# A change to a kernel

A Trainium2 kernel in raw Bass. Each change is traced through the code before it is run; then its result is given, and at the end why.

## The inputs

From the reference program:

~~~python
D_MODEL = 2048
BATCH = 1
SEQ = 256
DEPTH = 1
ATTN_HEADS = 16
ATTN_HEAD_DIM = 128
ATTN_W = ATTN_HEADS * ATTN_HEAD_DIM
SSM_HEADS = 32
SSM_HEAD_DIM = 64
SSM_W = SSM_HEADS * SSM_HEAD_DIM
MIX_W = ATTN_W + SSM_W
SSM_GROUPS = 8
SSM_HEADS_PER_GROUP = SSM_HEADS // SSM_GROUPS
SSM_STATE = 128
CONV_WIDTH = 5
CONV_DIM = SSM_W + 2 * SSM_GROUPS * SSM_STATE
CHUNK = 128
IN_W = 3 * ATTN_W + SSM_W + CONV_DIM + 2 * SSM_HEADS
DILATED_PATTERNS = ((128, 1), (512, 4), (2048, 16))
BLK = 64
NUM_BUCKETS = 32
MAX_DISTANCE = 1024
NEG_INF = -1e30
D_FF = 4 * D_MODEL
EPS = 1e-6
kernel_name = "hybrid_dilated_attn_ssd_block"
_drawn_inputs = setup_inputs
def setup_inputs(seed: int = 0) -> dict:
    key = jax.random.key(seed)
    ks = jax.random.split(key, 20)
    f32 = jnp.float32
    nrm = lambda k, shape, s: jax.random.normal(k, shape, f32) * s
    dt0 = jnp.exp(jax.random.uniform(ks[8], (DEPTH, 2, SSM_HEADS), f32,
                                     math.log(1e-3), math.log(1e-1)))
    return {
        "x": nrm(ks[0], (BATCH, SEQ, D_MODEL), 1.0),
        "norm_mix_g": 1.0 + nrm(ks[1], (DEPTH, D_MODEL), 0.02),
        "w_in": nrm(ks[2], (DEPTH, D_MODEL, IN_W), D_MODEL ** -0.5),
        "q_norm_g": 1.0 + nrm(ks[3], (DEPTH, ATTN_HEAD_DIM), 0.02),
        "k_norm_g": 1.0 + nrm(ks[4], (DEPTH, ATTN_HEAD_DIM), 0.02),
        "rel_bias": nrm(ks[5], (NUM_BUCKETS, ATTN_HEADS), 0.5),
        "conv_w": nrm(ks[6], (DEPTH, CONV_WIDTH, CONV_DIM), CONV_WIDTH ** -0.5),
        "conv_b": nrm(ks[7], (DEPTH, CONV_DIM), 0.01),
        "dt_bias": dt0 + jnp.log(-jnp.expm1(-dt0)),
        "a_log": jnp.log(jax.random.uniform(ks[9], (DEPTH, 2, SSM_HEADS), f32, 1.0, 16.0)),
        "d_skip": 1.0 + nrm(ks[10], (DEPTH, SSM_HEADS), 0.1),
        "ssd_norm_g": 1.0 + nrm(ks[11], (DEPTH, SSM_W), 0.02),
        "w_out": nrm(ks[12], (DEPTH, MIX_W, D_MODEL), MIX_W ** -0.5),
        "norm_mlp_g": 1.0 + nrm(ks[13], (DEPTH, D_MODEL), 0.02),
        "w_up": nrm(ks[14], (DEPTH, D_MODEL, D_FF), D_MODEL ** -0.5),
        "w_down": nrm(ks[15], (DEPTH, D_FF, D_MODEL), D_FF ** -0.5),
    }
def setup_inputs(seed=0):
    import zlib
    import numpy as np
    out = dict(_drawn_inputs(seed))
    spreads = {}
    factors = {'norm_mix_g': 2.921,
     'q_norm_g': 8.0,
     'k_norm_g': 8.0,
     'conv_b': 5.512,
     'ssd_norm_g': 4.533,
     'norm_mlp_g': 3.404}
    for name, (base, spread) in spreads.items():
        noise = np.random.default_rng([zlib.crc32(name.encode()), seed]).standard_normal(out[name].shape)
        drawn = base * np.exp(spread * noise) if base else spread * noise
        out[name] = __import__('jax').numpy.asarray(drawn.astype(out[name].dtype))
    for name, factor in factors.items():
        out[name] = (out[name] * factor).astype(out[name].dtype)
    return out
~~~

## The kernel

This version passes the check below. Parts that the changes do not touch are left out, as marked.

~~~python
import math
from contextlib import ExitStack
import numpy as np
import concourse.bass as bass
from concourse import mybir
P = 128
SEQ, D_MODEL, D_FF = 256, 2048, 8192
HEADS, HEAD_DIM = 16, 128
SSM_HEADS, SSM_DIM, GROUPS = 32, 64, 8
PER_GROUP = SSM_HEADS // GROUPS
CONV_DIM = 4096
TAPS = 5
# ... lines 13 to 38 left out
                         * np.float32(nb - max_exact)).astype(np.int32)
    return (rel > 0) * nb + np.where(n < max_exact, n, np.minimum(large, nb - 1))
def bias_constants():
    rel = np.arange(512) - (SEQ - 1)
    table = np.zeros((BUCKETS + 1, 512), np.float32)
    table[t5_bucket(rel), np.arange(512)] = 1.0
    count = sum(((np.abs(rel) <= window // 2) & (rel % step == 0)).astype(int) for window, step in PATTERNS)
    table[BUCKETS] = np.where(count > 0, np.log(np.maximum(count, 1)), -1e30)
    return table
def build(nc, x, norm_mix_g, w_in, q_norm_g, k_norm_g, rel_bias, conv_w, conv_b, dt_bias, a_log,
          d_skip, ssd_norm_g, w_out, norm_mlp_g, w_up, w_down, bias_table, out):
    f32, f32r = mybir.dt.float32, mybir.dt.float32r
    ALU, ACT, AX = mybir.AluOpType, mybir.ActivationFunctionType, mybir.AxisListType
    ds = bass.ds
    ctx = ExitStack()
    w_in_v = w_in[0].rearrange("(t p) n -> p t n", p=P)
    w_out_v = w_out[0].rearrange("(t p) n -> p t n", p=P)
    w_up_v = w_up[0].rearrange("(t p) n -> p t n", p=P)
    w_down_v = w_down[0].rearrange("(t p) n -> p t n", p=P)
    x_v = x[0].rearrange("(t p) (n c) -> p t n c", p=P, c=UNIT)
    out_v = out[0].rearrange("(t p) (n c) -> p t n c", p=P, c=UNIT)
    rel_rows = nc.dram_tensor("rel_rows", [HEADS, 512], f32).ap()
    rel_tiles = nc.dram_tensor("rel_tiles", [P, HEADS, ROW], f32).ap()
    decay_rows = nc.dram_tensor("decay_rows", [64, SEQ], f32).ap()
    with ctx:
        words = (nc.sbuf_usable_end - nc.sbuf_base - 64) // 32 * 8
        ctx.enter_context(nc.sbuf_tensor("arena", [P, words], f32))
        end = nc.sbuf_base
        top = [end - 4 * words]
        def place(name, shape, dt=f32, at=None):
            size = 4 * int(np.prod(shape[1:]))
            offset = top[0] if at is None else at
            if at is None:
                top[0] += (size + 31) // 32 * 32
                assert top[0] <= end, (name, top[0], end)
            return nc.alloc_sbuf_tensor_at(name, shape, dt, offset=offset)
        act_base = top[0]
        actT_hi = place("actT_hi", [P, KT, SEQ], f32r)
        actT_lo = place("actT_lo", [P, KT, SEQ], f32r)
        xres = place("xres", [P, 4, TT, UNIT], f32, at=act_base)
        cat_base = top[0]
        cat_hi = place("cat_hi", [P, 2 * KT, SEQ], f32r)
        cat_lo = place("cat_lo", [P, 2 * KT, SEQ], f32r)
        hid_hi = place("hid_hi", [P, KT, SEQ], f32r, at=cat_base)
        hid_lo = place("hid_lo", [P, KT, SEQ], f32r, at=cat_base + KT * SEQ * 4)
        raw = [place(f"raw{j}", [P, KC, UNIT]) for j in range(CH)]
        w_hi = [place(f"w_hi{j}", [P, KC, UNIT], f32r) for j in range(RING)]
# ... lines 86 to 91 stand in the diff
        small = place("small", [P, 48])
        halfneg = place("halfneg", [P, 8])
        dskip = place("dskip", [P, 16])
        dskip_all = place("dskip_all", [P, SSM_HEADS])
        tokp = place("tokp", [P, 5, 64])
        phase = top[0]
        x_in = place("x_in", [P, TT, D_MODEL], at=cat_base)
        junk = place("junk", [P, D_MODEL], at=cat_base + 16384)
        rowsA = place("rowsA", [P, P], at=cat_base + 24576)
        rowsB = place("rowsB", [114, P], at=cat_base + 25088)
        relw = place("relw", [BUCKETS + 1, HEADS], at=cat_base + 25600)
        reltab = place("reltab", [BUCKETS + 1, 512], at=cat_base + 25664)
        relout = place("relout", [HEADS, 512], at=cat_base + 27712)
        junk2 = place("junk2", [P, D_MODEL], at=phase + 16384)
        rs_row = place("rs_row", [P, SEQ], at=phase + 24576)
        rs_diag = place("rs_diag", [P, TT, P], at=phase + 25600)
        xg = [place(f"xg{i}", [P, KC, SEQ], at=phase + 2048 * i) for i in range(2)]
        ssd = [cat_base, cat_base + 16384, cat_base + 32768, cat_base + 32768 + 16384]
        def at_of(cursor, size):
            offset = cursor[0]
            cursor[0] += size
            return offset
        lo1 = [cat_base + 32768]
        dt_raw = place("dt_raw", [P, KT, 64], at=at_of(lo1, 4096))
# ... lines 116 to 121 stand in the diff
        xtok = place("xtok", [P, TT, SEQ], at=at_of(lo2, 2048))
        mean_sq = place("mean_sq", [P, SEQ], at=at_of(lo2, 1024))
# ... lines 124 to 129 stand in the diff
        cbm = place("cbm", [P, 6, P], at=at_of(hi1, 3072))
        mix = [place(f"mix{i}", [P, 6, P], at=at_of(hi1, 3072)) for i in range(PER_GROUP)]
        decay = place("decay", [P, 2, PER_GROUP, SEQ], at=at_of(hi1, 8192))
# ... lines 133 to 139 stand in the diff
        lo4 = [cat_base + 32768 + 16384]
        dtv = {n: place("dt_" + n, [64, SEQ], at=at_of(lo4, 1024))
               for n in ("v", "e", "r", "z", "z2", "p", "soft", "a")}
        prefix = place("prefix", [64, TT, P + 1], at=at_of(lo4, 1088))
        dt_rows = place("dt_rows", [64, 5, P], at=at_of(lo4, 2560))
        dtcol = place("dtcol", [64, 8], at=at_of(lo4, 64))
        one_row = place("one_row", [64, P], at=at_of(lo4, 512))
        qk_n = [place(n, [P, TT, UNIT], at=cat_base + 32768 * i + 12288) for i, n in enumerate(("q_n", "k_n"))]
        att = [phase]
        sq_tmp = place("sq_tmp", [P, TT, UNIT], at=at_of(att, 4096))
        v_hi, v_lo = (place(n, [P, TT, UNIT], f32r, at=at_of(att, 4096)) for n in ("v_hi", "v_lo"))
        qkT_hi, qkT_lo = (place(n, [P, 4, 2, SEQ], f32r, at=at_of(att, 8192)) for n in ("qkT_hi", "qkT_lo"))
        bias_t = [place(f"bias_t{i}", [P, ROW], at=at_of(att, 4 * ROW)) for i in range(2)]
        prob = [place(f"prob{i}", [P, TT, SEQ], at=at_of(att, 2048)) for i in range(2)]
        pT_hi, pT_lo = (place(n, [P, TT, SEQ], f32r, at=at_of(att, 2048)) for n in ("pT_hi", "pT_lo"))
        soft = place("soft", [P, 2, 4, TT], at=at_of(att, 64))
        qk_s = small[:, 8:32].rearrange("p (a h) -> p a h", a=3)
        assert att[0] <= end
        mlp = [phase + 4096]
        acc = place("acc", [P, 4, TT, UNIT], at=at_of(mlp, 16384))
        sq_junk = place("sq_junk", [P, UNIT], at=at_of(mlp, 2048))
        relu_t = place("relu_t", [P, 4, SEQ], at=at_of(mlp, 4096))
        relu_sq = place("relu_sq", [P, 4, SEQ], at=at_of(mlp, 4096))
        ssum = place("ssum", [P, TT, 4], at=at_of(mlp, 32))
        inv_ms = place("inv_ms", [P, 3, TT], at=at_of(mlp, 32))
        assert mlp[0] <= end
        psum = ctx.enter_context(nc.psum_tensor("psum", [P, 8, UNIT], f32))
        M0, M1 = psum[:, 6, :], psum[:, 7, :]
        def bank_pair(n):
            return psum[:, 2 * n:2 * n + 2, :]
        def tiles(n):
            return bank_pair(n).rearrange("p b (t s) -> p (b t) s", t=2)
        def sem(name):
            return ctx.enter_context(nc.semaphore(name))
# ... lines 174 to 180 stand in the diff
        x_sq, x_sq_dve, x_ms, x_rs, rs_diagonal, rs_spread, rs_row_in = (sem(n) for n in (
            "x_sq", "x_sq_dve", "x_ms", "x_rs", "rs_diagonal", "rs_spread", "rs_row_in"))
        params_t, params_ready, rel_done, rel_copied, rel_stored = (sem(n) for n in (
            "params_t", "params_ready", "rel_done", "rel_copied", "rel_stored"))
        xt_done, xg_ready, xh_ready, xl_ready = (sem(n) for n in ("xt_done", "xg_ready", "xh_ready", "xl_ready"))
        dt_hi_ready, dt_lo_ready, dt_done, dt_act, dt_step, dt_tok, decay_stored = (sem(n) for n in (
            "dt_hi_ready", "dt_lo_ready", "dt_done", "dt_act", "dt_step", "dt_tok", "decay_stored"))
        m0_free, m1_free = sem("m0_free"), sem("m1_free")
        xbc_in, conv_step, conv_tanh, xbc_ready = (sem(n) for n in (
            "xbc_in", "conv_step", "conv_tanh", "xbc_ready"))
        decay_in = sem("decay_in")
        args_ready, decays_ready, scaled, mix_ready, y_done = (sem(n) for n in (
            "args_ready", "decays_ready", "scaled", "mix_ready", "y_done"))
        x_transposed, xtok_ready, cb_done, cb_masked = (sem(n) for n in (
            "x_transposed", "xtok_ready", "cb_done", "cb_masked"))
        gated, gate_squared, norm_summed, ln_ready, rn_ready, newton_step, normed, ssd_hi, ssd_lo = (sem(n) for n in (
            "gated", "gate_squared", "norm_summed", "ln_ready", "rn_ready", "newton_step", "normed", "ssd_hi", "ssd_lo"))
        z_tanh, z_ready = sem("z_tanh"), sem("z_ready")
        qk_sq, qk_ss, qk_ms, qk_rs, qk_normed, v_high, v_low = (sem(n) for n in (
            "qk_sq", "qk_ss", "qk_ms", "qk_rs", "qk_normed", "v_high", "v_low"))
        bias_in = [sem(f"bias_in{i}") for i in range(2)]
        qk_transposed, qkT_ready, scores, logits, neg_max, probs, recip, p_normed = (sem(n) for n in (
            "qk_transposed", "qkT_ready", "scores", "logits", "neg_max", "probs", "recip", "p_normed"))
        qkT_high, pT_high = sem("qkT_high"), sem("pT_high")
        p_transposed, pT_ready, pv_done, att_hi, att_lo = (sem(n) for n in (
            "p_transposed", "pT_ready", "pv_done", "att_hi", "att_lo"))
        xres_in, added, squared_mid, mid_step = sem("xres_in"), sem("added"), sem("squared_mid"), sem("mid_step")
        relu_done, relu_squared, hid_hi_s, hid_lo_s, down_added, out_stored = (sem(n) for n in (
            "relu_done", "relu_squared", "hid_hi_s", "hid_lo_s", "down_added", "out_stored"))
        block = ctx.enter_context(nc.Block())
        def positive(count):
            return not isinstance(count, int) or count > 0
        def wait_low(eng, U, j):
            if j in DVE_CHUNKS:
                eng.wait_ge(lo_dve, len(DVE_CHUNKS) * U + DVE_CHUNKS.index(j) + 1)
            else:
                eng.wait_ge(lo_pool, len(POOL_CHUNKS) * U + POOL_CHUNKS.index(j) + 1)
        MIX_UNITS = 24
        OUT_U = MIX_UNITS
        MLP_U = OUT_U + 8
        @block.sync
        def _(sp):
            def load(U, j, pieces):
                if positive(U):
                    wait_low(sp, U - 1, j)
                at = 0
                for src in pieces:
# ... lines 228 to 319 left out
        def _(pool):
            pool.memset(ident[:, :], 1.0).then_inc(consts, 1)
            pool.memset(ones[:, :], 1.0).then_inc(consts, 1)
# ... lines 323 to 327 left out
            pool.memset(conv_in[:, :, :, SEQ + 2:SEQ + 4], 0.0).then_inc(consts, 1)
            pool.memset(dtcol[:, 3:4], 1.0).then_inc(consts, 1)
            pool.memset(mask[:, :, :], 1.0).then_inc(consts, 1)
            pool.wait_ge(consts, 10)
            pool.memset(dtcol[0:32, 3:4], -1.0).then_inc(consts, 1)
            pool.wait_ge(consts, 11)
            pool.affine_select(out=ident[:, :], in_=ident[:, :], compare_op=ALU.is_equal, fill=0.0, base=0,
                               pattern=[[-1, P]], channel_multiplier=1).then_inc(pool_masks, 1)
            for i in (0, 2):
                pool.affine_select(out=mask[:, i, :], in_=mask[:, i, :], compare_op=ALU.is_ge, fill=0.0, base=0,
                                   pattern=[[1, P]], channel_multiplier=-1).then_inc(pool_masks, 1)
            for i in (3, 5):
                pool.affine_select(out=mask[:, i, :], in_=mask[:, i, :], compare_op=ALU.is_ge, fill=0.0, base=0,
                                   pattern=[[-1, P]], channel_multiplier=1).then_inc(pool_masks, 1)
            pool.wait_ge(x_ms, 1)
            pool.tensor_tensor(small[:, 4:6], small[:, 2:4], halfneg[:, 0:2], ALU.pow).then_inc(x_rs, 1)
            def low(U, j):
                i = j % RING
                pool.wait_ge(hi_ready, CH * U + j + 1)
                pool.tensor_tensor(w_lo[i][:, :, :], raw[j][:, :, :], w_hi[i][:, :, :].bitcast(f32),
                                   ALU.subtract).then_inc(lo_pool, 1)
            def unit(U):
                for j in POOL_CHUNKS:
                    low(U, j)
            def qk_root(n):
                pool.wait_ge(qk_ms, n + 1)
                pool.tensor_tensor(qk_s[:, 2, :], qk_s[:, 1, :], halfneg[:, :], ALU.pow).then_inc(qk_rs, 1)
            def att_window(a):
                for s in range(WIN):
                    r, j = divmod(s, CH)
                    if j in POOL_CHUNKS:
                        low(12 + 3 * a + r, j)
                    if s == 11 + LEAD:
                        qk_root(2 * a)
                    if s == 19 + LEAD:
                        qk_root(2 * a + 1)
            for U in range(3):
                unit(U)
            with pool.Fori(3, 12) as U:
                unit(U)
            att_window(0)
            with pool.Fori(1, 4) as a:
                att_window(a)
            with pool.Fori(OUT_U, MLP_U + 32) as U:
                unit(U)
        @block.scalar
        def _(act):
# ... lines 375 to 380 stand in the diff
            act.wait_ge(table_in, 1)
            act.wait_ge(x_in_s[0], 16)
            act.activation(junk[:, :], x_in[:, 0, :], ACT.Square, accum_out=small[:, 0:1]).then_inc(x_sq, 1)
            act.wait_ge(x_in_s[1], 16)
            act.wait_ge(x_sq, 1)
            act.activation(junk[:, X_SPLIT:], x_in[:, 1, X_SPLIT:], ACT.Square, accum_out=small[:, 44:45]).then_inc(x_sq, 1)
            def x_high(R):
                r = R % 8
                act.wait_ge(xg_ready, R + 1)
                act.activation(actT_hi[:, KC * r:KC * r + KC, :], xg[R % 2][:, :, :], ACT.Copy).then_inc(xh_ready, 1)
            def high(U, j):
                act.wait_ge(raw_in[j], 48 * (U + 1))
                if positive(CH * U + j - RING + 1):
                    act.wait_ge(chunk_used, CH * U + j - RING + 1)
                act.activation(w_hi[j % RING][:, :, :], raw[j][:, :, :], ACT.Copy).then_inc(hi_ready, 1)
            def high_ahead(U0, s):
                n, j = divmod(s + LEAD, CH)
                high(U0 + n, j)
            def xbc_copy(G, i):
                act.wait_ge(chunk_used, 24 * G_pair(G, i) + CH * (i + 1))
                if not isinstance(G, int) or G > 1:
                    act.wait_ge(conv_step, 20 * (G - 1))
                act.wait_ge(consts, 8)
                act.activation(conv_in[:, i, :, 2:2 + SEQ], tiles(i), ACT.Copy).then_inc(xbc_in, 1)
            def G_pair(G, i):
                return (G - i) // 2 if isinstance(G, int) else pair_of[0]
            pair_of = [None]
            def z_tanh_of(m):
                act.wait_ge(chunk_used, 24 * (m + 1))
                act.wait_ge(gated, 2 * m + 1)
                act.activation(zs[:, :, :], tiles(2), ACT.Tanh, scale=0.5).then_inc(z_tanh, 1)
            def head_exp(H, h):
                act.wait_ge(args_ready, H + 1)
                act.activation(mix[h][:, :, :], mix[h][:, :, :], ACT.Exp).then_inc(decays_ready, 1)
            def conv_tanh_of(G):
                act.wait_ge(conv_step, 20 * (G + 1))
                act.activation(conv_t[:, :, :], conv[:, :, :], ACT.Tanh).then_inc(conv_tanh, 1)
            def ssd_slot(s, m, more=True):
                for i, o in enumerate(GROUP_SLOT):
                    G, k = 2 * m + i, s - o
                    if k in (0, 1):
                        for h in (2 * k, 2 * k + 1):
                            head_exp(4 * G + h, h)
                    if k == 2:
                        act.wait_ge(x_transposed, G + 1)
                        act.activation(xtok[:, :, :], M0.rearrange("p (t s) -> p t s", t=2), ACT.Copy)\
                            .then_inc(xtok_ready, 1)
# ... lines 428 to 433 stand in the diff
                        act.wait_ge(m1_free, G + 2)
                        act.activation(log_ms[:, :], mean_sq[:, :], ACT.Ln).then_inc(ln_ready, 1)
                        act.wait_ge(ln_ready, G + 1)
                        act.activation(rnorm[:, :], log_ms[:, :], ACT.Exp, scale=-0.5).then_inc(rn_ready, 1)
                    if k == 11:
                        act.wait_ge(normed, G + 1)
                        for c in range(2):
                            ins = act.activation(cat_hi[:, ds(KT + 2 * G + c, 1), :], gate_n[:, c:c + 1, :], ACT.Copy,
                                                 scale=parB[:, ds(96 + 2 * G + c, 1)])
                        ins.then_inc(ssd_hi, 1)
            def qk_square(n, a):
                i = n_parity[0]
                act.wait_ge(chunk_used, 24 * (4 + a) + CH * (i + 1))
                if positive(n):
                    act.wait_ge(qk_ss, n)
                act.activation(sq_tmp[:, :, :], bank_pair(i), ACT.Square).then_inc(qk_sq, 1)
            n_parity = [0]
            def v_copy(a):
                act.wait_ge(chunk_used, 24 * (5 + a))
                act.wait_ge(att_lo, 4 * a + 1)
                act.activation(v_hi[:, :, :], bank_pair(2), ACT.Copy).then_inc(v_high, 1)
            def att_slot(s, g):
                for h in range(4):
                    H = 4 * g + h
                    if s == h + 1:
                        act.wait_ge(qk_transposed, H + 1)
                        act.activation(qkT_hi[:, h, 0, :], (M0, M1)[h % 2][:, 0:SEQ], ACT.Copy, scale=gqk[:, 0:1])
                        act.activation(qkT_hi[:, h, 1, :], (M0, M1)[h % 2][:, SEQ:2 * SEQ], ACT.Copy)\
                            .then_inc(qkT_high, 1)
                    if s == 6 + 4 * h:
                        act.wait_ge(neg_max, H + 1)
                        for t in range(TT):
                            ins = act.activation(prob[h % 2][:, t, :], prob[h % 2][:, t, :], ACT.Exp,
                                                 bias=soft[:, h % 2, 1, t:t + 1], accum_out=soft[:, h % 2, 2, t:t + 1])
                        ins.then_inc(probs, 1)
                    if s == 8 + 4 * h:
                        act.wait_ge(p_transposed, H + 1)
                        act.activation(pT_hi[:, :, :], M1.rearrange("p (t s) -> p t s", t=2), ACT.Copy)\
                            .then_inc(pT_high, 1)
                    if s == 10 + 4 * h:
                        act.wait_ge(pv_done, H + 1)
                        act.activation(cat_hi[:, ds(H, 1), :], M1[:, 0:SEQ].rearrange("p (o s) -> p o s", o=1),
                                       ACT.Copy).then_inc(att_hi, 1)
            high(0, 0)
            act.wait_ge(rs_spread, 1)
            act.activation(rs_row[:, :], bank_pair(2)[:, 0, 0:SEQ], ACT.Copy).then_inc(rs_row_in, 1)
            high(0, 1)
# ... lines 481 to 487 left out
            act.activation(dt_hi[:, :, :], dt_raw[:, :, :], ACT.Copy).then_inc(dt_hi_ready, 1)
# ... lines 489 to 579 left out
            def hid_high(n, q):
                act.wait_ge(relu_squared, 4 * q + n + 1)
                act.activation(hid_hi[:, 4 * n:4 * n + 4, :], relu_sq[:, :, :], ACT.Copy).then_inc(hid_hi_s, 1)
# ... lines 583 to 594 left out
        def _(dve):
            tt_, ts_, stt_ = dve.tensor_tensor, dve.tensor_scalar, dve.scalar_tensor_tensor
# ... lines 597 to 605 left out
            tt_(small[:, 1:2], small[:, 1:2], small[:, 44:45], ALU.add).then_inc(x_sq_dve, 1)
# ... lines 607 to 615 left out
            def x_gain_root(R):
# ... lines 617 to 621 left out
                for k in range(KC):
                    ins = stt_(xg[R % 2][:, k, :], (M0, M1)[R % 2][:, SEQ * k:SEQ * (k + 1)],
                               parB[:, 64 + KC * R + k:65 + KC * R + k], rs_row[:, :], ALU.mult, ALU.mult)
                ins.then_inc(xg_ready, 1)
            def x_gain(R, g0):
# ... lines 627 to 634 left out
                tt_(xg[R % 2][:, :, :], (M0, M1)[R % 2].rearrange("p (t s) -> p t s", t=KC), gain, ALU.mult)\
                    .then_inc(xg_ready, 1)
            def x_low(R):
                r = R % 8
                dve.wait_ge(xh_ready, R + 1)
                tt_(actT_lo[:, KC * r:KC * r + KC, :], xg[R % 2][:, :, :],
                    actT_hi[:, KC * r:KC * r + KC, :].bitcast(f32), ALU.subtract).then_inc(xl_ready, 1)
            def low(U, j):
                i = j % RING
                dve.wait_ge(hi_ready, CH * U + j + 1)
                tt_(w_lo[i][:, :, :], raw[j][:, :, :], w_hi[i][:, :, :].bitcast(f32), ALU.subtract).then_inc(lo_dve, 1)
# ... lines 646 to 658 left out
            def mix_head(G, h):
# ... lines 660 to 667 left out
                tt_(w[:, 0:6:5, :], w[:, 0:3:2, :], w[:, 3:6:2, :], ALU.add).then_inc(mix_ready, 1)
# ... lines 669 to 686 left out
            def mask_cb(G):
                dve.wait_ge(cb_done, G + 1)
                cb = M1.rearrange("p (t l) -> p t l", l=P)
                for k0, k1, b in ((0, 2, 0), (2, 3, 3), (3, 4, 0), (4, 6, 2)):
                    ins = tt_(cbm[:, k0:k1, :], cb[:, b:b + k1 - k0, :], mask[:, k0:k1, :], ALU.mult)
                ins.then_inc(cb_masked, 1)
            def gate_group(G, i):
                dve.wait_ge(y_done, 4 * G + 8)
                for c in range(2):
                    ins = stt_(gate_t[:, c, :], xbc[:, c, :], dskip[:, ds(2 * G + c, 1)],
                               M0[:, SEQ * c:SEQ * (c + 1)], ALU.mult, ALU.add)
                ins.then_inc(m0_free, 1)
                dve.wait_ge(m0_free, G + 2)
                dve.wait_ge(z_ready, pair_of[0] + 1)
                tt_(gate[:, :, :], gate_t[:, :, :], zs[:, 2 * i:2 * i + 2, :], ALU.mult).then_inc(gated, 1)
            pair_of = [None]
            def group_mean(G):
                dve.wait_ge(norm_summed, G + 1)
                ts_(mean_sq[:, :], M1[:, 0:SEQ], 1.0 / (4 * 256), EPS, ALU.mult, ALU.add).then_inc(m1_free, 1)
            def group_norm(G):
                dve.wait_ge(rn_ready, G + 1)
                stt_(newton[:, :], rnorm[:, :], -0.5, rnorm[:, :], ALU.mult, ALU.mult).then_inc(newton_step, 1)
                dve.wait_ge(newton_step, 3 * G + 1)
                dve.wait_ge(m1_free, G + 2)
                tt_(newton[:, :], newton[:, :], mean_sq[:, :], ALU.mult).then_inc(newton_step, 1)
                dve.wait_ge(newton_step, 3 * G + 2)
                stt_(rnorm[:, :], newton[:, :], 1.5, rnorm[:, :], ALU.add, ALU.mult).then_inc(newton_step, 1)
                dve.wait_ge(newton_step, 3 * G + 3)
                rb = rnorm[:, :].rearrange("p (o s) -> p o s", o=1).broadcast_to([P, 2, SEQ])
                tt_(gate_n[:, :, :], gate[:, :, :], rb, ALU.mult).then_inc(normed, 1)
            def group_low(G):
                dve.wait_ge(normed, G + 1)
                dve.wait_ge(ssd_hi, G + 1)
                for c in range(2):
                    k = ds(KT + 2 * G + c, 1)
                    ins = stt_(cat_lo[:, k, :], gate_n[:, c:c + 1, :], parB[:, ds(96 + 2 * G + c, 1)],
                               cat_hi[:, k, :].bitcast(f32), ALU.mult, ALU.subtract)
                ins.then_inc(ssd_lo, 1)
            def z_silu(m):
                dve.wait_ge(z_tanh, m + 1)
                stt_(zs[:, :, :], zs[:, :, :], 1.0, tiles(2), ALU.add, ALU.mult).then_inc(z_ready, 1)
            def next_group(G, k):
                if k == 9:
                    silu(G)
                if 8 <= k < 12:
                    decay_args(G, k - 8)
            def ssd_slot(s, m, more=True):
                pair_of[0] = m
                for i, o in enumerate(GROUP_SLOT):
                    G, k = 2 * m + i, s - o
                    if k == 2:
                        mask_cb(G)
                    if 2 <= k < 6:
# ... lines 740 to 745 stand in the diff
                        group_norm(G)
                    if k == 11:
                        group_low(G)
                    if k in CONV_SLOTS and (i == 0 or more):
                        convolve(G + 1, 1 - i, CONV_SLOTS[k])
                    if i == 0 or more:
                        next_group(G + 1, k)
                if s == 2:
                    z_silu(m)
            def qk_sum(n):
                dve.wait_ge(qk_sq, n + 1)
                sq = sq_tmp[:, :, :].rearrange("p t (h e) -> p (t h) e", e=HEAD_DIM)
                dve.tensor_reduce(qk_s[:, 0, :], sq, axis=AX.X, op=ALU.add).then_inc(qk_ss, 1)
                dve.wait_ge(qk_ss, n + 1)
                ts_(qk_s[:, 1, :], qk_s[:, 0, :], 1.0 / HEAD_DIM, EPS, ALU.mult, ALU.add).then_inc(qk_ms, 1)
            def qk_norm(n, i, a):
                dve.wait_ge(qk_rs, n + 1)
                if positive(4 * a):
                    dve.wait_ge(qk_transposed, 4 * a)
                rs = qk_s[:, 2, :].rearrange("p (h o) -> p h o", o=1).broadcast_to([P, 8, HEAD_DIM])
                tt_(qk_n[i][:, :, :].rearrange("p t (h e) -> p (t h) e", e=HEAD_DIM),
                    bank_pair(i).rearrange("p t (h e) -> p (t h) e", e=HEAD_DIM), rs, ALU.mult).then_inc(qk_normed, 1)
            def att_slot(s, g):
                if s == 2:
                    dve.wait_ge(v_high, g + 1)
                    tt_(v_lo[:, :, :], bank_pair(2), v_hi[:, :, :].bitcast(f32), ALU.subtract).then_inc(v_low, 1)
                for h in range(4):
                    H = 4 * g + h
                    i = h % 2
                    if s == h + 1:
                        dve.wait_ge(qkT_high, H + 1)
                        stt_(qkT_lo[:, h, 0, :], (M0, M1)[i][:, 0:SEQ], gqk[:, 0:1],
                             qkT_hi[:, h, 0, :].bitcast(f32), ALU.mult, ALU.subtract)
                        tt_(qkT_lo[:, h, 1, :], (M0, M1)[i][:, SEQ:2 * SEQ], qkT_hi[:, h, 1, :].bitcast(f32),
                            ALU.subtract).then_inc(qkT_ready, 1)
                    if s == 5 + 4 * h:
                        dve.wait_ge(scores, H + 1)
                        dve.wait_ge(bias_in[i], 16 * (2 * g + h // 2 + 1))
                        dve.memset(small[:, 40:41], 0.0)
                        for t in range(TT):
                            ins = dve.tensor_tensor_reduce(
                                out=prob[i][:, t, :], in0=M0[:, SEQ * t:SEQ * (t + 1)],
                                in1=bias_t[i][:, P * (1 - t):P * (1 - t) + SEQ], scale=1.0, scalar=-3e38,
                                op0=ALU.add, op1=ALU.max, accum_out=soft[:, i, 0, t:t + 1])
                        ins.then_inc(logits, 1)
                        dve.wait_ge(logits, H + 3)
                        ts_(soft[:, i, 1, :], soft[:, i, 0, :], -1.0, None, ALU.mult).then_inc(neg_max, 1)
# ... lines 793 to 799 left out
                    if s == 8 + 4 * h:
                        dve.wait_ge(pT_high, H + 1)
                        tt_(pT_lo[:, :, :], M1.rearrange("p (t s) -> p t s", t=2), pT_hi[:, :, :].bitcast(f32),
                            ALU.subtract).then_inc(pT_ready, 1)
                    if s == 10 + 4 * h:
                        dve.wait_ge(att_hi, H + 1)
                        tt_(cat_lo[:, ds(H, 1), :], M1[:, 0:SEQ].rearrange("p (o s) -> p o s", o=1),
                            cat_hi[:, ds(H, 1), :].bitcast(f32), ALU.subtract).then_inc(att_lo, 1)
# ... lines 808 to 828 left out
            dve.tensor_copy(relout[:, :], M1[0:HEADS, :]).then_inc(rel_copied, 1)
            dve.wait_ge(dt_hi_ready, 1)
            tt_(dt_lo[:, :, :], dt_raw[:, :, :], dt_hi[:, :, :].bitcast(f32), ALU.subtract).then_inc(dt_lo_ready, 1)
# ... lines 832 to 839 left out
            def dt_softplus():
# ... lines 841 to 847 left out
                then_step(tt_(z, e, r, ALU.mult))
                then_step(tt_(z2, z, z, ALU.mult))
# ... lines 850 to 856 left out
            def dt_sums():
# ... lines 858 to 866 left out
                then_step(ts_(dt_rows[B, 2, :], prefix[B, 1, 0:P], -1.0, prefix[B, 0, P:P + 1], ALU.mult, ALU.subtract))
            def dt_tokens():
                dve.wait_ge(dt_tok, 1)
                dve.tensor_copy(tokp[:, :, :].rearrange("p a h -> p (a h)"), M1[:, 0:320]).then_inc(m1_free, 1)
# ... lines 871 to 907 left out
            def out_add(n):
                dve.wait_ge(chunk_used, CH * (OUT_U + n + 1))
                dve.wait_ge(xres_in, 32)
                if n < 4:
                    tt_(xres[:, n], bank_pair((0, 1, 2, 0)[n]), xres[:, n], ALU.add).then_inc(added, 1)
                else:
                    tt_(acc[:, n - 4], bank_pair((1, 2, 0, 1)[n - 4]), xres[:, n - 4], ALU.add).then_inc(added, 1)
# ... lines 915 to 938 left out
            def relu_square(n, q):
# ... lines 940 to 944 left out
                tt_(relu_sq[:, :, :], relu_t[:, :, :], relu_t[:, :, :], ALU.mult).then_inc(relu_squared, 1)
            def hid_low(n, q):
                dve.wait_ge(hid_hi_s, 4 * q + n + 1)
                tt_(hid_lo[:, 4 * n:4 * n + 4, :], relu_sq[:, :, :], hid_hi[:, 4 * n:4 * n + 4, :].bitcast(f32),
                    ALU.subtract).then_inc(hid_lo_s, 1)
# ... lines 950 to 973 left out
        def _(pe):
            def mm(o, lhsT, rhs, first, last, **kw):
                return pe.matmul(o, lhsT, rhs, start=first, stop=last, **kw)
            pe.sem_inc(y_done, PER_GROUP)
            def chunk_by_weights(U, j, pair, skip=False):
# ... lines 979 to 981 left out
                for kk in range(KC):
                    k = KC * j + kk
                    for c in range(4):
                        cols = slice(P * c, P * c + P)
                        for n, (w, a) in enumerate(((w_hi, actT_lo), (w_lo, actT_hi), (w_hi, actT_hi))):
                            ins = mm(res[:, c, :], w[i][:, kk, cols], a[:, k, :],
                                     k == 0 and n == 0 and c % 2 == 0,
                                     k == KT - 1 and n == 2, skip_group_check=True)
                ins.then_inc(chunk_used, 1)
            def chunk_by_tokens(U, j, pair, hi, lo, k0):
                wait_low(pe, U, j)
                i = j % RING
                for kk in range(KC):
                    k = KC * j + kk
                    for t in range(TT):
                        toks = slice(P * t, P * t + P)
                        for n, (a, w) in enumerate(((lo, w_hi), (hi, w_lo), (hi, w_hi))):
                            ins = mm(bank_pair(pair)[:, t, :], a[:, k0 + k, toks], w[i][:, kk, :],
                                     k == 0 and n == 0, k == KT - 1 and n == 2)
                ins.then_inc(chunk_used, 1)
            def rows_round(R):
                r = R % 8
                bank = (M0, M1)[R % 2]
                if positive(R - 1):
                    pe.wait_ge(xg_ready, R - 1)
                for kk in range(KC):
                    for t in range(TT):
                        k = KC * r + kk
                        src = (x_in[:, t, P * k:P * k + P] if R < 8 else
                               acc[:, k // 4, t, P * (k % 4):P * (k % 4) + P])
                        ins = pe.transpose(bank[:, SEQ * kk + P * t:SEQ * kk + P * t + P], src, ident[:, :])
                ins.then_inc(xt_done, 1)
            def ssd_slot(s, m):
                for i, o in enumerate(GROUP_SLOT):
                    G, k = 2 * m + i, s - o
                    if k == 1:
                        pe.wait_ge(xbc_ready, G + 1)
                        pe.wait_ge(m0_free, G + 1)
                        for t in range(TT):
                            for c in range(2):
                                ins = pe.transpose(M0[:, SEQ * t + P * c:SEQ * t + P * c + P],
                                                   xbc[:, c, P * t:P * t + P], ident[:, :])
                        ins.then_inc(x_transposed, 1)
                        pe.wait_ge(m1_free, G + 1)
                        for t in range(TT):
                            ins = mm(M1[:, SEQ * t:SEQ * (t + 1)], xbc[:, 2, P * t:P * t + P], xbc[:, 3, :], True, True)
                        ins.then_inc(cb_done, 1)
                    if k in (5, 7):
                        pe.wait_ge(xtok_ready, G + 1)
                        pe.wait_ge(mix_ready, 4 * G + k - 3)
                        for t in range(TT):
                            for h in (k - 5, k - 4):
                                ins = mm(M0[64 * (h % 2):64 * (h % 2) + 64, SEQ * (h // 2):SEQ * (h // 2 + 1)],
                                         xtok[:, t, 64 * h:64 * h + 64], mix[h][:, 4 * t:4 * t + 2, :],
                                         t == 0, t == TT - 1)
# ... lines 1037 to 1046 stand in the diff
                    H = 4 * g + h
                    if s == h:
                        pe.wait_ge(qk_normed, 2 * g + 2)
                        if h == 0:
                            pe.wait_ge(m0_free, 9)
                            pe.wait_ge(logits, 4 * g + 2)
                        if h == 1:
                            pe.wait_ge(m1_free, 9)
                            pe.wait_ge(att_lo, 4 * g + 1)
                        if h > 1:
                            pe.wait_ge(qkT_ready, H - 1)
                        for n in range(2):
                            for t in range(TT):
                                ins = pe.transpose((M0, M1)[h % 2][:, SEQ * n + P * t:SEQ * n + P * t + P],
                                                   qk_n[n][:, t, P * h:P * h + P], ident[:, :])
                        ins.then_inc(qk_transposed, 1)
                    if s == 4 + 4 * h:
                        pe.wait_ge(qkT_ready, 4 * g + max(h + 1, 3))
                        if h > 0:
                            pe.wait_ge(logits, H + 2)
                        for t in range(TT):
                            for n, (q, k) in enumerate(((qkT_lo, qkT_hi), (qkT_hi, qkT_lo), (qkT_hi, qkT_hi))):
                                ins = mm(M0[:, SEQ * t:SEQ * (t + 1)], q[:, h, 0, P * t:P * t + P], k[:, h, 1, :],
                                         n == 0, n == 2)
                        ins.then_inc(scores, 1)
                    if s == 7 + 4 * h:
                        pe.wait_ge(p_normed, H + 1)
                        if h == 0:
                            pe.wait_ge(qkT_ready, 4 * g + 4)
                        else:
                            pe.wait_ge(att_lo, H + 1)
                        for n in range(TT):
                            for t in range(TT):
                                ins = pe.transpose(M1[:, SEQ * n + P * t:SEQ * n + P * t + P],
                                                   prob[h % 2][:, t, P * n:P * n + P], ident[:, :])
                        ins.then_inc(p_transposed, 1)
                    if s == 9 + 4 * h:
                        pe.wait_ge(pT_ready, H + 1)
                        pe.wait_ge(v_low, g + 1)
                        for t in range(TT):
                            for n, (v, p) in enumerate(((v_lo, pT_hi), (v_hi, pT_lo), (v_hi, pT_hi))):
                                ins = mm(M1[:, 0:SEQ], v[:, t, P * h:P * h + P], p[:, t, :],
                                         t == 0 and n == 0, t == TT - 1 and n == 2)
                        ins.then_inc(pv_done, 1)
            pe.wait_ge(pool_masks, 1)
            pe.wait_ge(consts, 11)
            pe.wait_ge(rows_in, 128)
# ... lines 1094 to 1096 left out
            for R in range(3):
# ... lines 1098 to 1101 left out
                if R == 0:
                    pe.wait_ge(consts, 2)
                    pe.wait_ge(rs_diagonal, 2)
                    for t in range(TT):
                        ins = mm(bank_pair(2)[:, 0, P * t:P * (t + 1)], ones[:, :], rs_diag[:, t, :], True, True)
                    ins.then_inc(rs_spread, 1)
            def dt_unit():
                pe.wait_ge(xg_ready, 8)
                pe.wait_ge(dt_lo_ready, 1)
                for k in range(KT):
                    for n, (w, a) in enumerate(((dt_hi, actT_lo), (dt_lo, actT_hi), (dt_hi, actT_hi))):
                        ins = mm(M0[0:64, 0:SEQ], w[:, k, :], a[:, k, :], k == 0 and n == 0, k == KT - 1 and n == 2)
                ins.then_inc(dt_done, 1)
            for s in range(WIN):
# ... lines 1116 to 1121 left out
                if s == 5:
                    pe.wait_ge(relw_in, 32)
                    pe.wait_ge(xg_ready, 8)
                    mm(M1[0:HEADS, :], relw[:, :], reltab[:, :], True, True).then_inc(rel_done, 1)
                if s == 6:
                    dt_unit()
                if s == 12:
                    pe.wait_ge(rel_copied, 1)
                    pe.wait_ge(dt_step, DT_STEPS)
                    for i in range(5):
                        ins = pe.transpose(M1[:, 64 * i:64 * i + 64], dt_rows[:, i, :], ident[0:64, 0:64])
# ... lines 1133 to 1233 left out
~~~

## The check

Each version is built for the chip and then run in the instruction-level simulator with its race detector on. The run must end, and the outputs must be finite and agree with the reference within bounds. A version can fail by a data race, a semaphore race, a deadlock, NaN or inf, wrong values, a read of memory that it has not written, or a refusal by the build. The simulator fills memory that was never written with NaN and refuses most reads of bytes that still belong to an earlier tile.

## Change 1, to the kernel above

~~~diff
--- before.py
+++ after.py
@@ -86,6 +86,7 @@
         w_lo = [place(f"w_lo{j}", [P, KC, UNIT], f32r) for j in range(RING)]
         ident = place("ident", [P, P])
         ones = place("ones", [P, P])
+        ones_r = place("ones_r", [P, P], f32r)
         parA = place("parA", [P, P])
         parB = place("parB", [P, 114])
         gqk = place("gqk", [P, 1])
@@ -116,6 +117,7 @@
         dt_hi = place("dt_hi", [P, KT, 64], f32r, at=at_of(lo1, 4096))
         dt_lo = place("dt_lo", [P, KT, 64], f32r, at=at_of(lo1, 4096))
         lo2 = [cat_base + 32768]
+        lo3 = [cat_base]
         gate_t = place("gate_t", [P, 2, SEQ], at=at_of(lo2, 2048))
         gate = place("gate", [P, 2, SEQ], at=at_of(lo2, 2048))
         gate_sq = place("gate_sq", [P, 2, SEQ], at=at_of(lo2, 2048))
@@ -124,6 +126,8 @@
         log_ms = place("log_ms", [P, SEQ], at=at_of(lo2, 1024))
         rnorm = place("rnorm", [P, SEQ], at=at_of(lo2, 1024))
         newton = place("newton", [P, SEQ], at=at_of(lo2, 1024))
+        sq_hi = place("sq_hi", [P, 2, SEQ], f32r, at=cat_base + 32768)
+        sq_lo = place("sq_lo", [P, 2, SEQ], f32r, at=lo2[0] - 3072)
         gate_n = gate_t
         hi1 = [phase + 4096]
         mask = place("mask", [P, 6, P], at=at_of(hi1, 3072))
@@ -133,7 +137,6 @@
         zs = place("zs", [P, 4, SEQ], at=at_of(hi1, 4096))
         conv_in = place("conv_in", [P, 2, 4, SEQ + 4], at=at_of(hi1, 8320))
         assert hi1[0] <= end, (hi1[0], end)
-        lo3 = [cat_base]
         conv = place("conv", [P, 4, SEQ], at=at_of(lo3, 4096))
         conv_t = place("conv_t", [P, 4, SEQ], at=at_of(lo3, 4096))
         xbc = place("xbc", [P, 4, SEQ], at=at_of(lo3, 4096))
@@ -174,7 +177,7 @@
         raw_in = [sem(f"raw_in{j}") for j in range(CH)]
         hi_ready, lo_pool, lo_dve, chunk_used = sem("hi_ready"), sem("lo_pool"), sem("lo_dve"), sem("chunk_used")
         x_in_s = [sem(f"x_in{t}") for t in range(TT)]
-        table_in = sem("table_in")
+        table_in, ones_rounded, sq_high, sq_low = (sem(n) for n in ("table_in", "ones_rounded", "sq_high", "sq_low"))
         rows_in, relw_in, col_in, dtw_in, dskip_in = (sem(n) for n in (
             "rows_in", "relw_in", "col_in", "dtw_in", "dskip_in"))
         consts, pool_masks = sem("consts"), sem("pool_masks")
@@ -375,6 +378,7 @@
             act.dma_start(x_in[:, 1, :].rearrange("p (n c) -> p n c", c=UNIT), x_v[:, 1]).then_inc(x_in_s[1], 16)
             act.wait_ge(consts, 2)
             act.activation(junk[:, 0:1], ones[:, 0:1], ACT.Square).then_inc(table_in, 1)
+            act.activation(ones_r[:, :], ones[:, :], ACT.Copy).then_inc(ones_rounded, 1)
             act.dma_start(reltab[:, :], bias_table).then_inc(relw_in, 16)
             act.wait_ge(consts, 4)
             act.dma_start(relw[0:BUCKETS, :], rel_bias).then_inc(relw_in, 16)
@@ -428,6 +432,8 @@
                     if k == 8:
                         act.wait_ge(gated, G + 2)
                         act.activation(gate_sq[:, :, :], gate[:, :, :], ACT.Square).then_inc(gate_squared, 1)
+                        act.wait_ge(gate_squared, G + 1)
+                        act.activation(sq_hi[:, :, :], gate_sq[:, :, :], ACT.Copy).then_inc(sq_high, 1)
                     if k == 8 and (i == 0 or more):
                         conv_tanh_of(G + 1)
                     if k == 10:
@@ -740,6 +746,10 @@
                         mix_head(G, k - 2)
                     if k == 8:
                         gate_group(G, i)
+                    if k == 8:
+                        dve.wait_ge(sq_high, G + 1)
+                        tt_(sq_lo[:, :, :], gate_sq[:, :, :], sq_hi[:, :, :].bitcast(f32), ALU.subtract)\
+                            .then_inc(sq_low, 1)
                     if k == 9:
                         group_mean(G)
                     if k == 10:
@@ -1037,10 +1047,12 @@
                                 if t == TT - 1:
                                     ins.then_inc(y_done, 1)
                     if k == 9:
-                        pe.wait_ge(gate_squared, G + 1)
+                        pe.wait_ge(sq_low, G + 1)
+                        pe.wait_ge(ones_rounded, 1)
                         pe.wait_ge(cb_masked, G + 1)
                         for c in range(2):
-                            ins = mm(M1[:, 0:SEQ], ones[:, :], gate_sq[:, c, :], c == 0, c == 1)
+                            mm(M1[:, 0:SEQ], ones_r[:, :], sq_lo[:, c, :], c == 0, False)
+                            ins = mm(M1[:, 0:SEQ], ones_r[:, :], sq_hi[:, c, :], False, c == 1)
                         ins.then_inc(norm_summed, 1)
             def att_slot(s, g):
                 for h in range(4):
~~~

### Trace

1. The diff, hunk by hunk.
- `ones_r` [P, P] f32r is placed after `ones`: 512 bytes per partition, which moves `phase` up by 512.
- `lo3 = [cat_base]` is defined earlier, and the later definition is removed.
- `sq_hi` [P, 2, SEQ] f32r goes at `cat_base + 32768`, and `sq_lo` at `lo2[0] - 3072`.
- Semaphores `ones_rounded`, `sq_high` and `sq_low` are added.
- ScalarE copies `ones` into `ones_r`.
- ScalarE copies `gate_sq` into `sq_hi` at k == 8.
- VectorE writes `sq_lo = gate_sq - sq_hi` at k == 8.
- TensorE at k == 9 waits on `sq_low` and `ones_rounded`. Two fp32 matmuls into `M1[:, 0:SEQ]` become four f32r ones.

2. Space. KC is 2, because a 512-column bank splits into KC pieces of SEQ. KT is 16, so CH is 8.
- `actT` 32768, `cat` 65536 and `raw` 8·4096 = 32768 give 131072.
- `w_hi` and `w_lo` take 8192·RING, and RING is on a left-out line. RING of 4 gives 163840.
- The small tensors of the old kernel are 512+512+512+480+32+192+32+64+128+1280 = 3744, which gives 167584.
- The largest phase user is `hi1`: 4096+3072+3072+12288+8192+4096+8320 = 43136. The old total is 210720.
- The new total is 211232, against about 212992 less 64 if the usable end is the 208 KiB that the Trainium skill's SBUF page gives. RING of 5 would already have overflowed the passing version. The exact base is not printed, but a growth of 512 fits this sum with about 1.7 KB spare.

3. `lo3`. It is a list whose first user is still `conv`. The new lines do not advance it, so `conv`, `conv_t` and `xbc` keep their addresses.

4. Addresses of the aliases, relative to `cat_base + 32768`: `gate_t` 0, `gate` 2048, `gate_sq` 4096, `xtok` 6144, `mean_sq` 8192, `log_ms` 9216, `rnorm` 10240, `newton` 11264, end 12288. `sq_hi` covers 0..2048, exactly `gate_t` and therefore `gate_n`. `sq_lo` starts at 12288 - 3072 = 9216 and covers `log_ms` and `rnorm`. Neither touches `gate_sq`, `gate` or `mean_sq`.

5. Can `sq_hi` overwrite `gate_t` before its reader is done? The reader is the `tt_(gate..., gate_t..., zs...)` that raises `gated`. ScalarE waits `gated, G + 2`, as the old square did. For G = 0 that is 2, consistent with the seed implied by `z_tanh_of` waiting for `2 * m + 1`. It then waits `gate_squared, G + 1`, its own square, before the Copy reads `gate_sq`. The last `gate_t` reader has therefore finished.

6. Can `gate_n` overwrite `sq_hi` while TensorE still reads it? `group_norm` writes `gate_n` after `rn_ready, G + 1`. That comes after `ln_ready`, then `m1_free, G + 2`, then `group_mean`'s wait `norm_summed, G + 1`, which the last `sq_hi` matmul raises. TensorE completes matmuls in program order by the skill's TensorE page, so the last increment covers all four. VectorE's own `sq_hi` read precedes `sq_low` in that chain.

7. Can `sq_lo` be trampled by `log_ms` or `rnorm`? The Ln writes `log_ms` after `m1_free, G + 2`, by the same chain after `norm_summed`. `rnorm` follows `ln_ready`. In the other direction, `sq_lo` of group G must follow the readers of group G-1. The Exp reading `log_ms` is covered by `rn_ready`, awaited in `group_norm(G-1)`. The last `rnorm` reader raises `normed`, and `group_low(G-1)` waits for it before the later `gate_group(G)`. This needs the two groups' slots to start no fewer than three apart. `GROUP_SLOT` is left out, but `gate_t` and `gate_n` already share bytes and need that separation.

8. Does the next group's `gate_sq` or `gate` write meet an old reader, now that TensorE's `gate_squared` wait is gone? `gate_sq` is now read by ScalarE's Copy and VectorE's subtract. `group_mean(G)` waits `norm_summed` ← `sq_low` ← `sq_high` ← `gate_squared`. `gate_group(G+1)` comes later on VectorE, and the square of G+1 waits for its `gated`. With G = 7 as last there is no successor. At attention time `cat_lo` row 0 is written after the whole chain; `k_n` starts at 12288, past `sq_lo`, and `q_n` is in the other half.

9. First-time bytes. `dt_raw`, `dt_hi` and `dt_lo` occupy 0..12288 of the same half. TensorE reads `dt_hi` and `dt_lo` in `dt_unit`, long before its matmuls raise the `y_done` that `gate_group(0)` awaits. Both new buffers are written whole, 2·256 columns, before each read, so no NaN fill is exposed.

10. `ones_r`. The pool writes `ones` as its second `consts` increment, and ScalarE has already waited `consts, 2`. The bytes of `ones_r` belong to no other name. TensorE waits `ones_rounded, 1`, raised once by the Copy. Closed.

11. Does VectorE's new wait close a cycle? At k == 8 it runs `gate_group` (raising `gated` to G + 2), then waits `sq_high, G + 1`. ScalarE at k == 8 needs `gated`, then its own square, then the Copy, and only afterwards enters `conv_tanh_of(G + 1)`. ScalarE's `high_ahead` needs `chunk_used` for chunk s+LEAD-RING, an earlier chunk if LEAD is below RING; those constants and the window loops are left out. Previously VectorE waited one slot later for `norm_summed`, which needed the same square. No printed line forms a cycle.

12. Does TensorE's wait hold? `sq_low, G + 1` has one incrementer, and `cb_masked, G + 1` still protects M1 from `mask_cb`. For c = 0 the flags are start, then accumulate; for c = 1 accumulate, then stop. Only one start falls on M1's columns 0..255, so all four products add, and the skill's PSUM rule on `first_mm` is met. Operands are both f32r, each 128 rows, with 256 moving columns.

13. Values. `sq_hi` is rounded on write and `sq_lo` holds the remainder; ones are exact. The sum of both is scaled by 1/(4·256) as before, so accuracy stays near fp32. Every new semaphore has a single incrementing engine, awaited by exact count. The additions read and write SBUF only outside the matmul.

14. Weighing. The riskiest access is `sq_lo` sitting on `log_ms` and `rnorm`; it is closed by `act.wait_ge(m1_free, G + 2)` on one side and `rn_ready`/`normed` on the other. Remaining doubt lies in the left-out slot constants and the exact space limit. A pass is expected.

Verdict before the run: it passes the check (chance of passing: 85 in 100).

### Result

The version passed the check.

## Why change 1 passed

A near version failed with a data race:

~~~text
RaceCondition: Single-core race (core 0)
WRITE(q_n_132) without proper synchronization with prior op READ(xbc_119) which is PE instruction #2689, but this WRITE is only synchronized with PE instructions through #2664.
Prior Instruction I-7767 :  PE Matmult wait:S[m0_free]>=8 out=[dt.float32@psum_set+3072:[[4096, 128], [1, 128]]] in=[dt.float32@ident_72_set:[[128, 128], [1, 128]], dt.float32@xbc_119_set:[[1024, 128], [1, 128]]] start_tensor_calc=True stop_tensor_calc=True is_transpose=True tile_size=(128, 128) tile_position=(0, 0) 
[cut]
~~~

From that version to this one:

~~~diff
--- before.py
+++ after.py
@@ -127,5 +127,6 @@
         rnorm = place("rnorm", [P, SEQ], at=at_of(lo2, 1024))
         newton = place("newton", [P, SEQ], at=at_of(lo2, 1024))
-        sq_hi, sq_lo = (place(n, [P, 2, SEQ], f32r, at=at_of(lo3, 2048)) for n in ("sq_hi", "sq_lo"))
+        sq_hi = place("sq_hi", [P, 2, SEQ], f32r, at=cat_base + 32768)
+        sq_lo = place("sq_lo", [P, 2, SEQ], f32r, at=lo2[0] - 3072)
         gate_n = gate_t
         hi1 = [phase + 4096]
~~~

The change could most easily have broken over where the two new tiles sit in reused bytes. In the near version both came from `at=at_of(lo3, 2048)`, which advances `lo3` by 4096. The three `lo3` allocations that follow then shift: `conv` to 4096, `conv_t` to 8192 and `xbc` to 12288..16384, counted from `cat_base`. `q_n` is placed at `cat_base + 12288` and is also 4096 bytes, so it covers exactly `xbc`.

The message names that pair. `qk_norm`'s write of `q_n` is ordered with PE only through #2664, while #2689 reads `xbc`. Its wait `m0_free>=8` equals `G + 1` for G = 7, the last group's transpose.

Here `sq_hi` sits at `cat_base + 32768` and `sq_lo` at `lo2[0] - 3072`, so `lo3` is untouched. `xbc` ends at 12288, where `q_n` begins. As in the kernel before the change, disjoint bytes protect the pair, not a wait.

The new sharing is ordered by waits. The `sq_hi` copy waits `gated, G + 2`. Later writes of `gate_n`, `log_ms` and `rnorm` follow `norm_summed`, through `group_mean` and `m1_free, G + 2`.

The deciding rule comes from the code's addresses and the message: bytes shared by two names need an ordering between their users.

On a chip. No chip run of this version is shown, and a pass in the simulator leaves that open.

The trace in hindsight. The deciding step is 3: the new lines "do not advance" `lo3`, so `xbc` keeps its address. Steps 5 to 7 order the new sharing. Recounted: `lo2` ends at 12288, `sq_lo` covers 9216..11264, and the small tensors sum to 3744. Step 3 did not spell out that `xbc` ends exactly where `q_n` begins; step 8 gave 12288 only against `sq_lo`. Step 5 checked `gate_t`'s reader but not the previous group's `gate_n` readers, which share those bytes. Step 2 guessed RING as 4, step 7 rested on the left-out `GROUP_SLOT`, and step 11 on the left-out LEAD, RING and window loops. The pass settles the space, slot and deadlock doubts for the build and simulator only.

To carry over. When a change adds tiles to an arena with running cursors, recompute the addresses of every later allocation on that cursor and compare them with tiles placed at fixed offsets. Then, for each tile laid over old names, find the wait that orders both sides.
